# A change to a kernel

A Trainium2 kernel in raw Bass. Each change is traced through the code before it is run; then its result is given, and at the end why.

## The inputs

From the reference program:

~~~python
D_MODEL = 2048
BATCH = 1
SEQ = 256
DEPTH = 1
HEAD_DIM = 128
N_HEADS_TOTAL = D_MODEL // HEAD_DIM
N_HEADS_A = N_HEADS_TOTAL // 2
N_HEADS_B = N_HEADS_TOTAL - N_HEADS_A
DIFF_QK_DIM = HEAD_DIM // 2
WIDTH_A = N_HEADS_A * HEAD_DIM
WIDTH_B = N_HEADS_B * HEAD_DIM
MIX_WIDTH = WIDTH_A + WIDTH_B
IN_PROJ_WIDTH = 3 * WIDTH_A + 3 * WIDTH_B
DILATED_PATTERNS = ((128, 1), (512, 4), (2048, 16))
D_FF = -(-8 * D_MODEL // (3 * 256)) * 256
ROPE_THETA = 10000.0
RMS_EPS = 1e-6
Q_BLOCK = 128
CHUNK = 64
ROPE_THETA_2 = 500000.0
N_MEM = 256
EPS = 1e-6
MLA_HEADS = 8
MLA_NOPE = 128
MLA_ROPE = 64
MLA_V = 128
MLA_Q_LORA = 512
MLA_KV_LORA = 256
DSA_HEADS = 8
DSA_HEAD_DIM = 128
DSA_ROT = DSA_HEAD_DIM // 4
IDX_HEADS = 16
IDX_DIM = 64
IDX_ROT = IDX_DIM // 4
TOPK_MAX = 256
X_HEADS = 4
X_HEAD_DIM = 128
D_FF_2 = 4 * D_MODEL
MIX_WIDTH_2 = MLA_HEADS * MLA_V + DSA_HEADS * DSA_HEAD_DIM
D_IN = int(sum(IN_SPLITS))
_drawn_inputs = setup_inputs
def setup_inputs(seed=0):
    out = dict(first_inputs(seed))
    for name, value in second_inputs(seed + 1).items():
        if name != "x":
            out[name + "_2"] = value
    return out
def setup_inputs(seed=0):
    import zlib
    import numpy as np
    out = dict(_drawn_inputs(seed))
    spreads = {}
    factors = {'g_out_a': 2.715,
     'lambda_q1': 2.81,
     'lambda_k1': 8.0,
     'lambda_q2': 8.0,
     'g_subln_b': 3.432,
     'g_mix_2': 2.994,
     'g_cq_2': 8.0,
     'g_ckv_2': 8.0,
     'g_cross_2': 8.0,
     'g_mem_2': 8.0,
     'g_mlp_2': 9.739,
     'g_final_2': 7.868}
    for name, (base, spread) in spreads.items():
        noise = np.random.default_rng([zlib.crc32(name.encode()), seed]).standard_normal(out[name].shape)
        drawn = base * np.exp(spread * noise) if base else spread * noise
        out[name] = __import__('jax').numpy.asarray(drawn.astype(out[name].dtype))
    for name, factor in factors.items():
        out[name] = (out[name] * factor).astype(out[name].dtype)
    return out
~~~

## The kernel

This version passes the check below. Parts that the changes do not touch are left out, as marked.

~~~python
import numpy as np
import concourse.bass as bass
from concourse import mybir
F32 = mybir.dt.float32
F32R = mybir.dt.float32r
I32 = mybir.dt.int32
ALU = mybir.AluOpType
ACT = mybir.ActivationFunctionType
AX = mybir.AxisListType.X
P = 128
S = 256
MT = S // P
D = 2048
KD = D // P
# ... lines 15 to 19 left out
EPS = 1e-6
# ... lines 21 to 53 left out
class Signal:
    def __init__(self, sem, step=1):
        self.sem, self.step, self.n, self.values, self.counted = sem, step, 0, {}, False
    def next(self, *name):
        self.n += self.step
        self.values[name] = self.n
        return self.sem, self.step
    def at(self, *name):
        return self.sem, self.values[name] if self.counted else 1
    def now(self):
        return self.sem, self.n
# ... lines 65 to 69 left out
def build(nc, a, out):
# ... lines 71 to 85 left out
    x = sb("x_res", "x", 0, [MT, D])
    h_hi = sb("h_hi", "h", 0, [KD, S], F32R)
    h_lo = sb("h_lo", "h", 16 * KB, [KD, S], F32R)
    acc = [sb(f"ada_acc{i}", "acc", 8 * KB * i, [D]) for i in range(2)]
# ... lines 90 to 104 left out
    mhalf = small("minus_half", [16])
    sil = small("silu_c", [KD])
    sq = small("sum_of_squares", [32])
    sq2 = small("root_mean_square", [32])
# ... lines 109 to 118 left out
    norm_x = [sb(f"norm_x{m}", "big", 8 * KB * m, [D]) for m in range(MT)]
# ... lines 120 to 122 left out
    gate_row = sb("gate_row", "big", 50 * KB, [D])
# ... lines 124 to 143 left out
    post_tmp = [sb(f"post_tmp{m}", "big", (24 + 8 * m) * KB, [D]) for m in range(MT)]
# ... lines 145 to 147 left out
    memt = sb("mem_rows", "h", 16 * KB, [MT, D])
    mem_hi = sb("mem_hi", "big", 24 * KB, [KD, S], F32R)
    mem_lo = sb("mem_lo", "big", 40 * KB, [KD, S], F32R)
    junk_m = sb("junk_m", "big", 16 * KB, [D])
    kx = sb("cross_k", "big", 56 * KB, [MT, 512])
    work1 = [sb(f"w1_{n}", "big", (48 + o) * KB, [w]) for n, o, w in (("qT", 0, TILE), ("kT", 4, TILE), ("s0", 8, 512), ("s1", 10, TILE))]
# ... lines 154 to 173 left out
    work2 = [sb(f"w2_{n}", region, o * KB, [TILE]) for n, region, o in (("qT", "big", 40), ("kT", "big", 44), ("s0", "acc", 0), ("s1", "big", 48))]
    work3 = [sb(f"w3_{n}", "big", o * KB, [TILE]) for n, o in (("qT", 32), ("pT", 36), ("s0", 52), ("s1", 56))]
# ... lines 176 to 181 left out
    g_row = sb("g_final_rows", "acc", 0, [D])
# ... lines 183 to 307 left out
    s_v, s_a, s_g = signal("s_vector_own"), signal("s_scalar_own"), signal("s_pool_own")
# ... lines 309 to 312 left out
    s_sqs, s_rsq, s_nx, s_nxa = (signal(n) for n in ("s_squares", "s_root", "s_rows_v", "s_rows_a"))
# ... lines 314 to 334 left out
    for g in range(4):
        QT, KT = (w[:, :].rearrange("p (u n) -> p u n", u=4) for w in work1[:2])
        qk = lambda base, g=g: [(mu * S + m * P, proj[:, m, base + 512 * mu + P * g:base + 512 * mu + P * (g + 1)]) for mu in range(2) for m in range(MT)]
        units.append(dict(
            name=f"B{g}", p=1, par=g % 2, diff=True, normed=True, nkts=(1, 2), scale=64 ** -0.5, buf=work1, q=qk(3072), k=qk(4096),
# ... lines 340 to 343 left out
    for g in range(2):
        QT, KT = (w[:, :].rearrange("p (u n) -> p u n", u=4) for w in work1[:2])
        qk = lambda base, g=g: two(lambda i, m: (i * S + m * P, proj[:, m, base + (4 * g + i) * P:base + (4 * g + i + 1) * P]))
        units.append(dict(
            name=f"A{g}", p=1, par=g, diff=False, normed=True, nkts=(1, 2), scale=128 ** -0.5, buf=work1, q=qk(0), k=qk(1024),
# ... lines 349 to 353 left out
    for g in range(2):
        qk = lambda base, g=g: two(lambda i, m: (i * S + m * P, pj[:, m, base + (4 * g + i) * P:base + (4 * g + i + 1) * P]))
        units.append(dict(
            name=f"D{g}", p=1, par=g, diff=False, normed=False, nkts=(1, 2), scale=128 ** -0.5, buf=work2, q=qk(O_QD), k=qk(O_KD),
# ... lines 358 to 361 left out
    for g in range(2):
        qrv = qr[:, :, :, :].rearrange("p m h n -> p m (h n)")
        units.append(dict(
            name=f"M{g}", p=1, par=g, diff=False, normed=False, nkts=(1, 2), scale=192 ** -0.5, buf=work2,
# ... lines 366 to 373 left out
    CROSS = [dict(name=f"X{g}", g=g, bank=4 + 2 * g, scale=128 ** -0.5, qT=b[0], pT=(b[1], b[0]), sc=b[2:]) for g, b in enumerate((work2, work3))]
    mix_col = lambda k: k * P if k < 8 else 3072 + 512 * (k % 2) + P * ((k - 8) // 2)
    MIX_KTS = {"B0": range(8, 12), "B1": range(12, 16), "A0": range(0, 4), "A1": range(4, 8)}
    def mix_parts(kt):
        return (h_hi[:, kt, :], h_lo[:, kt, :]) if kt < 8 else (mixb_hi[:, kt - 8, :], mixb_lo[:, kt - 8, :])
    def mix_bank_parts(key, b):
        k = MIX_KTS[key][2 * b]
        both = (h_hi[:, k:k + 2, :], h_lo[:, k:k + 2, :]) if k < 8 else (mixb_hi[:, k - 8:k - 6, :], mixb_lo[:, k - 8:k - 6, :])
        return [part.rearrange("p k n -> p (k n)") for part in both]
    mix2_col = lambda kt: O_QI + kt * P if kt < 8 else O_QD + (kt - 8) * P
    def mix2_parts(kt, n=1):
        src, k = (mix0, kt) if kt < 4 else (mix1, kt - 4) if kt < 8 else ((h_hi, h_lo), kt)
        return [part[:, k:k + n, :].rearrange("p k n -> p (k n)") for part in src]
    def x_half(m, c):
        return x[:, m, c * TILE:(c + 1) * TILE]
    def y_half(name, m, c):
        b = BANKS[name][c][m]
        return ps[:, b:b + 2, :]
    def in_banks(ap):
        return ap.rearrange("p (b n) -> p b n", b=2)
    def root_slots(u):
        n = 4 if u["diff"] else 8
        return slice(16 + 8 * u["par"], 16 + 8 * u["par"] + n)
    def pair_of(u, t):
        b0 = 4 * u["p"] + 2 * t
        return ps[:, b0:b0 + 2, :]
    ROWS2 = [(0, "g_pre_attn"), (16, "g_pre_ffn"), (32, "g_mix_2"), (48, "g_cross_2"), (64, "g_mem_2"), (80, "g_mlp_2"),
             (96, "g_cq_2"), (100, "g_ckv_2"), (102, "g_post_ffn"), (118, "g_out_a"), (119, "g_subln_b")]
    def load_rows2(queue, signal, row, name):
        n = a[name].shape[1] // P
        queue.dma_start(vec2[row:row + n, :], a[name].rearrange("o (k n) -> (o k) n", n=P)).then_inc(*signal.next())
    def sync_program(Y):
        Y.dma_start(vec1[0:16, :], a["c"].rearrange("o (k n) -> (o k) n", n=P)).then_inc(*s_parc.next())
        Y.dma_start(ident[:, :], a["k_ident"]).then_inc(*s_parc.next())
        Y.dma_start(vec1[16:112, :], a["b_ada"].rearrange("o (k n) -> (o k) n", n=P)).then_inc(*s_par.next())
        Y.dma_start(vec1[112:128, :], a["g_post_attn"].rearrange("o (k n) -> (o k) n", n=P)).then_inc(*s_par.next())
        for f, (kind, i) in enumerate(fetches):
            r = f % RAW
            if f == 2:
                Y.dma_start(memt[:, :, :], a["mem_2"][0].rearrange("(m p) d -> p m d", p=P)).then_inc(*s_mem.next())
            if f == 6:
                Y.dma_start(x[:, :, :], a["x"][0].rearrange("(m p) d -> p m d", p=P)).then_inc(*s_x.next())
            if f >= RAW:
                was, j = fetches[f - RAW]
                if was == "w":
                    Y.wait_ge(*s_lo.at(j))
                else:
                    Y.wait_ge(*s_ada.at(j))
            if kind == "w":
                src, width = weights[i]
                dst = raw[r][:, 0:2 * width].rearrange("p (k n) -> p k n", k=src.shape[1]) if width else raw[r][:, :]
                if i in w_also:
                    also, c0 = w_also[i]
                    Y.dma_start(dst[:, :, c0:width], also).then_inc(*s_raw[r].next(f))
                    dst = dst[:, :, 0:c0]
            elif i < 64:
                _, c, kt = ADA[i]
                src = a["w_ada"][0][kt * P:(kt + 1) * P, 0:2 * D].rearrange("p (t n) -> p t n", t=2)[:, :, c * BANK:(c + 1) * BANK]
                dst = raw[r][:, :].rearrange("p (t n) -> p t n", t=2)
            else:
                part, kt, half = ADA[i]
                src = a["w_ada"][0][kt * P:(kt + 1) * P, part * D + half * TILE:part * D + (half + 1) * TILE]
                dst = raw[r][:, :]
            Y.dma_start(dst, src).then_inc(*s_raw[r].next(f))
        for m in range(MT):
            for c in range(2):
                Y.wait_ge(*(s_fin.at(m, c) if c else s_fina.at(m)))
                Y.dma_start(out[0, m * P:(m + 1) * P, c * TILE:(c + 1) * TILE], x[:, m, c * TILE:(c + 1) * TILE]).then_inc(*s_out.next(m, c))
        Y.wait_ge(*s_out.at(1, 1))
    def pool_program(G):
        G.memset(vec2[:, :], 0.0).then_inc(*s_vec2.next())
        G.memset(mhalf[:, :], -0.5).then_inc(*s_half.next())
        G.wait_ge(*s_vec2.at())
        for row, name in ROWS2[5:]:
            load_rows2(G, s_parg, row, name)
        G.dma_start(inv[:, :], a["k_inv"].to_broadcast([P, NROT])).then_inc(*s_park.next())
        for i, name in enumerate(("positions", "positions_2")):
            for m in range(MT):
                G.dma_start(posi[:, 2 * i + m:2 * i + m + 1], a[name].rearrange("o (m p) -> m p o", p=P)[m]).then_inc(*s_park.next())
        for i, name in enumerate(("lambda_q1", "lambda_k1", "lambda_q2", "lambda_k2")):
            G.dma_start(lamv[:, i, :], a[name].to_broadcast([P, 64])).then_inc(*s_parl.next())
        G.dma_start(causal[:, :], a["k_causal"]).then_inc(*s_parl.next())
        G.dma_start(chunk[:, :], a["k_chunk"]).then_inc(*s_parl.next())
        G.dma_start(dilated[:, :], a["k_dilated"]).then_inc(*s_parl.next())
        G.wait_ge(*s_half.at())
        def root(slot, n, scale, *name):
            G.tensor_scalar(sq2[:, slot:slot + n], sq[:, slot:slot + n], scale, EPS, ALU.mult, ALU.add).then_inc(*s_g.next())
            G.wait_ge(*s_g.now())
            G.tensor_tensor(sq2[:, slot:slot + n], sq2[:, slot:slot + n], mhalf[:, 0:n], ALU.pow).then_inc(*s_rsq.next(*name))
        def rows(name, slot):
            for m in range(MT):
                G.wait_ge(*s_sqs.at(name, m))
                root(slot + m, 1, 1.0 / D, name, m)
        rows("x", 0)
        rows("mem", 2)
        def own(ins):
            ins.then_inc(*s_g.next())
            G.wait_ge(*s_g.now())
        def head_factors(u):
            f, r = sq2[:, root_slots(u)], rden[u["par"]][:, 0:8:2] if u["diff"] else rden[u["par"]][:, :]
            G.wait_ge(*s_pr.at(u["name"], 1))
            own(G.tensor_tensor(f, r, r, ALU.mult))
            G.wait_ge(*s_sqs.at(u["name"]))
            own(G.tensor_tensor(f, f, sq[:, root_slots(u)], ALU.mult))
            own(G.tensor_scalar(f, f, 1.0 / P, EPS, ALU.mult, ALU.add))
            own(G.tensor_tensor(f, f, mhalf[:, 0:4 if u["diff"] else 8], ALU.pow))
            G.tensor_tensor(f, f, r, ALU.mult).then_inc(*s_rsq.next(u["name"]))
        def rows_of_halves(name, slots):
            for m in range(MT):
                s0, s1 = slots[0] + m, slots[1] + m
                for c in range(2):
                    G.wait_ge(*s_sqs.at(name, m, c))
                own(G.tensor_tensor(sq[:, s0:s0 + 1], sq[:, s0:s0 + 1], sq[:, s1:s1 + 1], ALU.add))
                root(s0, 1, 1.0 / D, name, m)
        for name in STARTS:
            head_factors(U[name])
        rows_of_halves("y_attn", (2, 4))
        rows_of_halves("ffn", (0, 6))
        rows_of_halves("y_ffn", (2, 4))
        rows_of_halves("mix", (X_SLOT["mix"], X_SLOT["mix"] + 2))
        for i, n in ((1, 256), (0, 512)):
            for m in range(MT):
                G.wait_ge(*s_sqs.at("latent", m, i))
                root(2 * m + i, 1, 1.0 / n, "latent", m, i)
        for name in ("cross", "mlp", "final"):
            rows_of_halves(name, (X_SLOT[name], X_SLOT[name] + 2))
    def tensor_program(T):
        def transposes(bank, items):
            for col, src in items:
                ins = T.transpose(ps[:, bank + col // BANK, col % BANK:col % BANK + P], src, ident[:, :])
            return ins
        def products(dst, ah, al, bh, bl, first, last):
            T.matmul(dst, ah, bh, start=first, stop=False)
            T.matmul(dst, al, bh, start=False, stop=False)
            return T.matmul(dst, ah, bl, start=False, stop=last)
        def col_tile(n, j, nk, b0, hi, lo, between=None):
            width = weights[n][1]
            T.wait_ge(*s_lo.at(n))
            wh, wl = whi[n % SPLIT], wlo[n % SPLIT]
            for kk in range(2):
                k, c = 2 * j + kk, slice(kk * width, (kk + 1) * width)
                for m in range(MT):
                    c_m = slice(m * P, (m + 1) * P)
                    ins = products(ps[:, b0 + m, 0:width], hi[:, k, c_m], lo[:, k, c_m], wh[:, c], wl[:, c], k == 0, k == nk - 1)
                    if kk == 1 and m == 1:
                        ins.then_inc(*s_mm.next(n))
                    if between:
                        between(2 * kk + m)
        def half_tile(name, n, half, hi, lo, ms, first, last, columns=(0, 1)):
            wh, wl = whi[n % SPLIT], wlo[n % SPLIT]
            for m in ms:
                for i in columns:
                    c, c_m = slice(i * BANK, (i + 1) * BANK), slice(m * P, (m + 1) * P)
                    ins = products(ps[:, BANKS[name][half][m] + i, :], hi[:, c_m], lo[:, c_m], wh[:, c], wl[:, c], first, last)
            return ins
        def row_ends(name, n0, nk, parts, between=None, ready=None):
            ends = range(2 * nk - 4, 2 * nk)
            for c in ends:
                if ready:
                    ready(c)
                T.wait_ge(*s_lo.at(n0 + c))
                ins = half_tile(name, n0 + c, 1, *parts(c), (0,), c == nk, c == 2 * nk - 1)
            ins.then_inc(*s_y.next(name, 0))
            if between:
                between()
            for c in ends:
                half_tile(name, n0 + c, 1, *parts(c), (1,), c == nk, c == 2 * nk - 1).then_inc(*s_mm.next(n0 + c))
        def ring_stage(name, n0, nk, hook):
            parts = lambda c: (src_hi[c % 4], src_lo[c % 4])
            for c in range(2 * nk - 4):
                hook(c)
                T.wait_ge(*s_srcl.at(name, c))
                T.wait_ge(*s_lo.at(n0 + c))
                half_tile(name, n0 + c, c // nk, *parts(c), range(MT), c % nk == 0, c % nk == nk - 1).then_inc(*s_mm.next(n0 + c))
            row_ends(name, n0, nk, parts, None, lambda c: T.wait_ge(*s_srcl.at(name, c)))
        def x_transposes(i, g, m):
            b = X_BANKS[i][g][0]
            for k in range(4):
                ins = T.transpose(ps[:, b + k // 2, (k % 2) * S + m * P:(k % 2) * S + (m + 1) * P], x[:, m, (4 * g + k) * P:(4 * g + k + 1) * P], ident[:, :])
            ins.then_inc(*s_nt.next(i, g, m))
        def second_blocks(i, j):
            if j == 0:
                for m in range(MT):
                    T.wait_ge(*s_xa.at(i - 1, m, 1))
                T.wait_ge(*s_hl.at(i, 3))
            if j < 2:
                for m in range(MT):
                    x_transposes(i, 2 + j, m)
        def ada_sums(part, bank, quarters=(0, 1, 2, 3)):
            for q in quarters:
                if q == 0:
                    T.wait_ge(*s_ada.at(PART_AT[part] + 31))
                for k in range(4 * q, 4 * q + 4):
                    ins = T.matmul(ps[:, bank, k:k + 1], acc[ACC_OF[part]][:, k * P:(k + 1) * P], one[:, :], start=True, stop=True)
                if q == 3:
                    ins.then_inc(*s_adat.next(part))
        def ada_block_sums(c, q):
# ... lines 571 to 732 left out
        for v in range(28):
# ... lines 734 to 759 left out
            if v == 27:
                T.wait_ge(*s_sqs.at("y_attn", 0, 0))
# ... lines 762 to 842 left out
        def heads_2(name, t):
# ... lines 844 to 857 left out
            if step == 8 and name[0] == "D":
# ... lines 859 to 1014 left out
    def scalar_program(A):
# ... lines 1016 to 1024 left out
        def square(src, slot, junk, *name):
            A.activation(junk, src, ACT.Square, accum_out=sq[:, slot:slot + 1]).then_inc(*s_sqs.next(*name))
        def post(b0, dst, width, *name):
            A.activation(dst, ps[:, b0:b0 + 2, 0:width], ACT.Copy).then_inc(*s_post.next(*name))
        def h_group(i, g, pairs, gain, shift, xT=None, halves=(0, 1)):
            for n in halves:
# ... lines 1031 to 1033 left out
                for kk in range(2):
                    kt = k + kk
                    src = xT[:, kt, :] if xT is not None else ps[:, pairs[g][n], kk * S:(kk + 1) * S]
                    if shift is None:
                        ins = A.activation(h_hi[:, kt, :], src, ACT.Copy, scale=gain[:, kt:kt + 1])
                    else:
                        ins = A.activation(h_hi[:, kt, :], src, ACT.Identity, scale=gain[:, kt:kt + 1], bias=shift[:, kt:kt + 1])
# ... lines 1041 to 1043 left out
                for kt in (k, k + 1):
                    if kt >= 8:
                        A.wait_ge(*s_hl.at(i, (kt - 8) // 2))
                    ins = A.activation(norm_f[:, kt % 8, :], xT[:, kt, :], ACT.Identity, scale=gain[:, kt:kt + 1], bias=shift[:, kt:kt + 1])
                ins.then_inc(*s_hh.next(i, k // 2))
        H_PAIRS = [(2, 3), (4, 5), (6, 7), (2, 3)]
        def norm(i, name, slot, n_next):
# ... lines 1051 to 1054 left out
            for m in range(MT):
                A.wait_ge(*s_rsq.at(name, m))
                A.activation(norm_x[m][:, TILE:], x[:, m, TILE:], ACT.Copy, scale=sq2[:, slot + m:slot + m + 1]).then_inc(*s_nxa.next(i, m))
# ... lines 1058 to 1062 left out
        def x_square(i, name, m, c, junk):
            A.wait_ge(*s_xa.at(i, m, c))
            A.wait_ge(*s_sqs.now())
            square(x_half(m, c), X_SLOT[name] + 2 * c + m, junk, name, m, c)
        def y_square(name, m, c, n0, nk, junk):
            A.wait_ge(*(s_mm.at(n0 + nk - 1) if c == 0 else s_y.at(name, 0) if m == 0 else s_mm.at(n0 + 2 * nk - 1)))
            A.wait_ge(*s_sqs.now())
            square(y_half(name, m, c), (2, 4)[c] + m, in_banks(junk), f"y_{name}", m, c)
        def scaled_post(b0, dst, width, root, *name):
            for m in range(MT):
                A.wait_ge(*s_rsq.at(root, m))
                ins = A.activation(dst[:, m, :], ps[:, b0 + m, 0:width], ACT.Copy, scale=sq2[:, X_SLOT[root] + m:X_SLOT[root] + m + 1])
            ins.then_inc(*s_post.next(*name))
        def unit_step(u, step):
# ... lines 1077 to 1088 left out
            elif step in (3, 4):
# ... lines 1090 to 1093 left out
                for i in range(4):
                    c = 4 * t + i
                    ins = A.activation(sc[:, i, :], sc[:, i, :], ACT.Exp, bias=nm[u["par"]][:, c:c + 1], scale=u["scale"], accum_out=den[u["par"]][:, c:c + 1])
# ... lines 1097 to 1104 left out
            elif step == 9 and u["normed"]:
                n_out = 2 if u["diff"] else 4
                for t in range(MT):
                    A.wait_ge(*s_o.at(name, t))
                    for i in range(n_out):
                        k = root_slots(u).start + n_out * t + i
                        ins = A.activation(sc1[:, (4 * t + i) * P:(4 * t + i + 1) * P], pair_of(u, t)[:, 0, i * P:(i + 1) * P], ACT.Square,
                                           accum_out=sq[:, k:k + 1])
                ins.then_inc(*s_sqs.next(name))
            elif step == 10 and u["diff"]:
                A.wait_ge(*s_rsq.at(name))
                for t in range(MT):
                    for i in range(2):
                        k = root_slots(u).start + 2 * t + i
                        ins = A.activation(u["out"](t)[:, i, :], pair_of(u, t)[:, 0, i * P:(i + 1) * P], ACT.Copy, scale=sq2[:, k:k + 1])
                    ins.then_inc(*s_oa.next(name, t))
        def mix_hi(key):
            A.wait_ge(*s_mixt.at(1, key))
            col = C_GSUB if key[0] == "B" else C_GOUT
            for b in range(2):
                A.activation(mix_bank_parts(key, b)[0], ps[:, MIX_AT[key][1] + b, :], ACT.Copy, scale=cols[:, col:col + 1]).then_inc(*s_mixa.next(1, key, b))
# ... lines 1126 to 1129 left out
        A.activation(sil_t[:, :], cols[:, 0:16], ACT.Exp, scale=-1.0).then_inc(*s_sile.next())
        A.wait_ge(*s_cols.at())
        for b in range(8):
            A.wait_ge(*s_memt.at(b // 2))
            for kk in range(2):
                kt = 2 * b + kk
                ins = A.activation(mem_hi[:, kt, :], ps[:, b, kk * S:(kk + 1) * S], ACT.Copy, scale=cols[:, C_GMEM + kt:C_GMEM + kt + 1])
# ... lines 1137 to 1140 left out
        def mem_post(b0, dst, name):
            for m in range(MT):
                A.wait_ge(*s_rsq.at("mem", m))
                ins = A.activation(dst[:, m, :], ps[:, b0 + m, :], ACT.Copy, scale=sq2[:, 2 + m:3 + m])
            ins.then_inc(*s_post.next(name))
        for n in range(40):
# ... lines 1147 to 1151 left out
            if n in (1, 2):
                A.wait_ge(*s_rsq.at("x", n - 1))
                A.activation(norm_x[n - 1][:, :], x[:, n - 1, :], ACT.Copy, scale=sq2[:, n - 1:n]).then_inc(*s_nxa.next("x", n - 1))
            if n in (2, 3):
                if n == 3:
                    A.wait_ge(*s_sqs.at("mem", 0))
# ... lines 1158 to 1215 left out
        for i in range(DFF1 // BANK):
# ... lines 1217 to 1223 left out
            for j in range(8):
                n = N_UP1[i] + j
                ahead(n + 3)
                if j == 1:
# ... lines 1228 to 1230 left out
                    A.activation(sg1[:, :, :], ps[:, 0:2, :], ACT.Exp, scale=-1.0).then_inc(*s_ge.next(i))
# ... lines 1232 to 1255 left out
        def post_2(x):
            kind, i, _, _, width = SLOTS2[x]
            b0 = 2 * (x % 2)
            if kind == "in2":
                for m in range(MT):
                    A.wait_ge(*s_rsq.at("mix", m))
                    factor = sq2[:, X_SLOT["mix"] + m:X_SLOT["mix"] + m + 1]
                    ins = A.activation(pj[:, m, W2_C[i]:W2_C[i] + width], ps[:, b0 + m, 0:width], ACT.Copy, scale=factor)
                    if i == 1:
                        ins = A.activation(pj[:, m, O_KI:IN2], ps[:, b0 + m, CKR:CKR + KIW], ACT.Copy, scale=factor)
# ... lines 1266 to 1285 left out
        def latent_square(m, i):
            c0, w = ((O_CQ, 512), (O_CKV, 256))[i]
            A.wait_ge(*s_post.now())
            A.wait_ge(*s_sqs.now())
            square(pj[:, m, c0:c0 + w], 2 * m + i, cq_junk[:, 0:w], "latent", m, i)
        def latents_hi(kind):
            A.wait_ge(*s_ltt.at(kind))
            for b, blocks in enumerate([(4, 5)] if kind == "kv" else [(0, 1), (2, 3)]):
                for k in blocks:
                    ins = A.activation(cq_hi[:, k, :], ps[:, 4 + b, (k % 2) * S:(k % 2 + 1) * S], ACT.Copy, scale=cols[:, C_GCQ + k:C_GCQ + k + 1])
# ... lines 1296 to 1348 left out
        def cross_exp(u, t):
            A.wait_ge(*s_ng.at(u["name"], t))
            for i in range(2):
                sc, c = u["sc"][t][:, i * S:(i + 1) * S], 2 * t + i
                ins = A.activation(sc, sc, ACT.Exp, bias=nm[u["g"]][:, c:c + 1], scale=u["scale"], accum_out=den[u["g"]][:, c:c + 1])
# ... lines 1354 to 1392 left out
        def relu(i):
# ... lines 1394 to 1396 left out
            for m in range(MT):
                A.wait_ge(*s_rsq.at("mlp", m))
                ins = A.activation(r2[i % 2][:, m, :], ps[:, 2 * (i % 2) + m, :], ACT.Relu, scale=sq2[:, X_SLOT["mlp"] + m:X_SLOT["mlp"] + m + 1])
# ... lines 1400 to 1420 left out
        for c in range(2 * nk - 3):
# ... lines 1422 to 1424 left out
            if c == 3:
                hidden_copy(15)
                A.wait_ge(*s_hide.at(2, 15))
                A.dma_start(g_row[:, :], a["g_final_2"].rearrange("(o d) -> o d", o=1).to_broadcast([P, D])).then_inc(*s_gfin.next())
# ... lines 1429 to 1433 left out
        for m in range(MT):
            A.wait_ge(*s_rsq.at("final", m))
            A.wait_ge(*s_fin.at("xg", m))
            A.activation(x_half(m, 0), xg[:, m, :], ACT.Copy, scale=sq2[:, X_SLOT["final"] + m:X_SLOT["final"] + m + 1]).then_inc(*s_fina.next(m))
    def vector_program(V):
# ... lines 1439 to 1444 left out
        def ada(i):
# ... lines 1446 to 1453 left out
            else:
                V.wait_ge(*s_ada.at(i - 2))
                V.scalar_tensor_tensor(dst, src, c, dst, ALU.mult, ALU.add).then_inc(*s_ada.next(i))
        def ada_block(i):
# ... lines 1458 to 1465 left out
            else:
                V.wait_ge(*s_ada.at(i - 2))
                V.scalar_tensor_tensor(dst, src, w, dst, ALU.mult, ALU.add).then_inc(*s_ada.next(i))
# ... lines 1469 to 1475 left out
        def first_gain(c):
            V.wait_ge(*s_adat.at("in", c))
            bank, k = 6 + c % 2, 4 * c
            V.tensor_tensor(mod[:, k:k + 4], ps[:, bank, 0:4], cols[:, C_BADA + k:C_BADA + k + 4], ALU.add)
            own(V.tensor_tensor(mod[:, 16 + k:20 + k], ps[:, bank, 4:8], cols[:, C_BADA + 16 + k:C_BADA + 20 + k], ALU.add))
            V.scalar_tensor_tensor(gsc[:, k:k + 4], mod[:, 16 + k:20 + k], 1.0, cols[:, C_GPRE + k:C_GPRE + k + 4], ALU.add, ALU.mult).then_inc(*s_gsc.next("in", c))
            V.wait_ge(*s_gsc.at("in", c))
        def own(ins):
            ins.then_inc(*s_v.next())
            V.wait_ge(*s_v.now())
        def modulation(part, bank):
            V.wait_ge(*s_adat.at(part))
            V.tensor_tensor(mod[:, part * 16:part * 16 + 16], ps[:, bank, 0:KD], cols[:, C_BADA + part * 16:C_BADA + part * 16 + 16], ALU.add).then_inc(*s_mod.next(part))
        def gain(part, gcol):
            V.wait_ge(*s_mod.at(part))
            V.scalar_tensor_tensor(gsc[:, :], mod[:, part * 16:part * 16 + 16], 1.0, cols[:, gcol:gcol + 16], ALU.add, ALU.mult).then_inc(*s_gsc.next(part))
            V.wait_ge(*s_gsc.at(part))
        def gate_diagonal(part, gcol, step):
            if step == 0:
                V.wait_ge(*s_mod.at(part))
                own(V.tensor_tensor(gsc[:, :], mod[:, part * 16:part * 16 + 16], cols[:, gcol:gcol + 16], ALU.mult))
# ... lines 1497 to 1499 left out
        def h_group(i, g, pairs, gain_, shift, xT=None):
            for n in range(2):
# ... lines 1502 to 1509 left out
                else:
                    for kt, src in srcs:
                        f = V.tensor_scalar(norm_f[:, kt % 8, :], src, gain_[:, kt:kt + 1], shift[:, kt:kt + 1], ALU.mult, ALU.add)
                    own(f)
# ... lines 1514 to 1516 left out
        def norm_rows(i, name, slot, n_next):
            for m in range(MT):
                V.wait_ge(*s_rsq.at(name, m))
                V.tensor_scalar(norm_x[m][:, 0:TILE], x[:, m, 0:TILE], sq2[:, slot + m:slot + m + 1], None, ALU.mult).then_inc(*s_nx.next(i, m))
# ... lines 1521 to 1524 left out
        def x_add(i, name, m, c, n0, nk):
            V.wait_ge(*(s_mm.at(n0 + nk - 1) if c == 0 else s_y.at(name, 0) if m == 0 else s_mm.at(n0 + 2 * nk - 1)))
            V.tensor_tensor(in_banks(x_half(m, c)), in_banks(x_half(m, c)), y_half(name, m, c), ALU.add).then_inc(*s_xa.next(i, m, c))
        def gate_first(name, m, dst):
            V.wait_ge(*s_sqs.at(f"y_{name}", m, 0))
            V.tensor_tensor(in_banks(dst), y_half(name, m, 0), in_banks(gate_row[:, 0:TILE]), ALU.mult).then_inc(*s_half0.next(name, m))
        def gate_rest(i, name, m, first):
            V.wait_ge(*s_sqs.at(f"y_{name}", m, 1))
            V.tensor_tensor(in_banks(post_tmp[m][:, TILE:]), y_half(name, m, 1), in_banks(gate_row[:, TILE:]), ALU.mult).then_inc(*s_yf.next(i, m))
            V.wait_ge(*s_rsq.at(f"y_{name}", m))
            V.wait_ge(*s_yf.at(i, m))
            V.wait_ge(*s_half0.at(name, m))
            for c in range(2):
                V.scalar_tensor_tensor(x_half(m, c), (first, post_tmp[m][:, TILE:])[c], sq2[:, 2 + m:3 + m], x_half(m, c), ALU.mult, ALU.add).then_inc(*s_xa.next(i, m, c))
        def rope_step(src, dst, heads, half, rot, m, tmp, step, *name):
# ... lines 1540 to 1550 left out
            elif step == 3:
                V.wait_ge(*s_v.now())
                V.tensor_tensor(d4[:, :, 0, :], t4[:, :, 0, :], u[0], ALU.subtract)
            else:
                V.tensor_tensor(d4[:, :, 1, :], t4[:, :, 1, :], u[1], ALU.add).then_inc(*s_rope.next(*name))
                V.wait_ge(*s_rope.at(*name))
        def unit_step(u, step):
            name, scale = u["name"], u["scale"]
            sc01 = u["buf"][2:]
            if step in (2, 3):
# ... lines 1561 to 1567 left out
                if u["mask"] is None:
                    own(V.tensor_copy(sc4, s_ps))
                else:
                    own(V.tensor_tensor(sc4, s_ps, u["mask"](t).unsqueeze(1).unsqueeze(1).to_broadcast([P, 2, 2, nk]), ALU.add))
                own(V.tensor_reduce(c, flat.rearrange("p (u n) -> p u n", u=4), AX, ALU.max))
                V.tensor_scalar(c, c, -scale, None, ALU.mult).then_inc(*s_ng.next(name, t))
            elif step == 5:
                for t in range(MT):
# ... lines 1576 to 1579 left out
                    if u["diff"]:
                        own(V.reciprocal(r, d))
                        own(V.scalar_tensor_tensor(r[:, 1:4:2], r[:, 1:4:2], lam[:, 3:4], d[:, 0:4:2], ALU.mult, ALU.mult))
                        for h in range(2):
                            ins = V.scalar_tensor_tensor(sc[:, 2 * h, :], sc[:, 2 * h + 1, :], r[:, 2 * h + 1:2 * h + 2], sc[:, 2 * h, :], ALU.mult, ALU.add)
# ... lines 1585 to 1588 left out
            elif step == (10 if u["normed"] else 9) and not u["diff"]:
                factors = sq2[:, root_slots(u)] if u["normed"] else rden[u["par"]][:, :]
                for t in range(MT):
                    V.wait_ge(*(s_rsq.at(name) if u["normed"] else s_o.at(name, t)))
# ... lines 1593 to 1606 left out
        def padded(c0, name, step, dst=None, bank=None):
            if step == 0:
                own(V.memset(pad[:, :, :, :], 0.0))
# ... lines 1610 to 1620 left out
        own(V.tensor_scalar(sil_t[:, :], sil_t[:, :], 1.0, None, ALU.add))
        own(V.reciprocal(sil_t[:, :], sil_t[:, :]))
# ... lines 1623 to 1628 left out
        own(V.tensor_copy(posf[:, :], posi[:, :]))
# ... lines 1630 to 1632 left out
        own(ins)
        for c in range(2):
# ... lines 1635 to 1637 left out
            own(V.tensor_scalar(rnd[:, :, :], ang[:, :, :], 1 / PI2, 0.25 * (1 - c), ALU.mult, ALU.add))
            own(V.tensor_scalar(rnd[:, :, :], rnd[:, :, :], MAGIC, None, ALU.add))
            own(V.tensor_scalar(rnd[:, :, :], rnd[:, :, :], -MAGIC, None, ALU.add))
            src, dst = ang[:, :, :], angr[:, c, :, :]
            for piece in (PI_A, PI_B, PI_C):
                own(V.scalar_tensor_tensor(dst, rnd[:, :, :], -piece, src, ALU.mult, ALU.add))
                src = dst
            if c == 0:
                own(V.tensor_scalar(dst, dst, np.pi / 2, None, ALU.add))
# ... lines 1647 to 1650 left out
        own(V.tensor_tensor(lamv[:, 0:4:2, :], lamv[:, 0:4:2, :], lamv[:, 1:4:2, :], ALU.mult))
        V.tensor_reduce(lam[:, 0:2], lamv[:, 0:4:2, :], AX, ALU.add).then_inc(*s_lam.next())
# ... lines 1653 to 1664 left out
        for n in range(40):
# ... lines 1666 to 1669 left out
            if n == 13:
                V.wait_ge(*s_lame.at())
                own(V.tensor_tensor(lam[:, 2:3], lam[:, 1:2], lam[:, 0:1], ALU.subtract))
                V.tensor_scalar(lam[:, 3:4], lam[:, 2:3], -(0.8 - 0.6), None, ALU.add)
# ... lines 1674 to 1684 left out
        def rope_group(g, m):
# ... lines 1686 to 1692 left out
            own(V.tensor_tensor(u[1], lo, sin.to_broadcast([P, 2, 4, 64]), ALU.mult))
            V.tensor_tensor(lo, t4[:, :, 0:8:2, :], u[0], ALU.subtract)
            V.tensor_tensor(hi, t4[:, :, 1:8:2, :], u[1], ALU.add).then_inc(*s_rope.next(f"A{g}", m))
# ... lines 1696 to 1740 left out
        for i in range(DFF1 // BANK):
# ... lines 1742 to 1751 left out
            for j in range(8):
                beat(N_UP1[i] + j)
                if j == 2:
                    V.wait_ge(*s_ge.at(i))
                    own(V.tensor_scalar(sg1[:, :, :], sg1[:, :, :], 1.0, None, ALU.add))
                if j == 3:
                    V.reciprocal(sg1[:, :, :], sg1[:, :, :]).then_inc(*s_v.next())
                if j == 4:
                    V.wait_ge(*s_v.now())
# ... lines 1761 to 1774 left out
        def indexer(m, b):
            nk = (m + 1) * P
            if b in (4, 6, 8, 10):
                g = b // 2 - 2
                V.wait_ge(*s_ixr.at(m, g))
                for i in range(4):
# ... lines 1781 to 1783 left out
                    else:
                        ins = V.scalar_tensor_tensor(score[:, 0:nk], rel[g % 2][:, i, 0:nk], w_h, score[:, 0:nk], ALU.mult, ALU.add)
                    if i < 3:
                        own(ins)
                ins.then_inc(*s_ixv.next(m, g))
                V.wait_ge(*s_ixv.at(m, g))
            if b == 11:
                own(V.memset(score[0:64, nk - 64:nk], DROPPED))
            if 11 <= b < 15:
                for r in (2 * b - 22, 2 * b - 21):
                    src = kept if r else score
                    own(V.max(m8[:, :], src[:, 0:nk]))
                    own(V.match_replace(kept[:, 0:nk], m8[:, :], src[:, 0:nk], TAKEN))
            if b == 14:
                own(V.tensor_scalar(selb[:, m, 0:nk], kept[:, 0:nk], (DROPPED + TAKEN) / 2, NEG, ALU.is_ge, ALU.mult))
        def latents(i, kind):
            for m in range(MT):
                c0, w = ((O_CQ, 512), (O_CKV, 256))[i]
                V.wait_ge(*s_rsq.at("latent", m, i))
                V.tensor_scalar(pj[:, m, c0:c0 + w], pj[:, m, c0:c0 + w], sq2[:, 2 * m + i:2 * m + i + 1], None, ALU.mult).then_inc(*s_ltv.next(m, kind))
# ... lines 1804 to 1821 left out
        def block_2(t):
# ... lines 1823 to 1838 left out
            if t == 2:
# ... lines 1840 to 1842 left out
                own(ins)
# ... lines 1844 to 1879 left out
        def cross_max(u, t):
            sc, c = u["sc"][t][:, 0:2 * S], nm[u["g"]][:, 2 * t:2 * t + 2]
            V.wait_ge(*s_sc.at(u["name"], t))
            own(V.tensor_copy(sc, ps[:, u["bank"] + t, :]))
            own(V.tensor_reduce(c, sc.rearrange("p (u n) -> p u n", u=2), AX, ALU.max))
            V.tensor_scalar(c, c, -u["scale"], None, ALU.mult).then_inc(*s_ng.next(u["name"], t))
# ... lines 1886 to 1943 left out
        for c in range(2 * nk - 2):
# ... lines 1945 to 1948 left out
            if c in (nk + 6, nk + 7):
                m = c - nk - 6
                V.wait_ge(*s_gfin.at())
                V.wait_ge(*s_sqs.at("final", m, 0))
# ... lines 1953 to 1955 left out
        for m in range(MT):
            V.wait_ge(*s_rsq.at("final", m))
            V.scalar_tensor_tensor(x_half(m, 1), x_half(m, 1), sq2[:, X_SLOT["final"] + m:X_SLOT["final"] + m + 1], g_row[:, TILE:], ALU.mult, ALU.mult).then_inc(*s_fin.next(m, 1))
    count_only = Counting()
    for program in (tensor_program, vector_program, scalar_program, pool_program, sync_program):
# ... lines 1961 to 1973 left out
def kernel(**inputs):
# ... lines 1975 to 1983 left out
    out = nc.dram_tensor("out_x", (1, S, D), F32, kind="ExternalOutput").ap()
# ... lines 1985 to 1987 left out
~~~

## The check

Each version is built for the chip and then run in the instruction-level simulator with its race detector on. The run must end, and the outputs must be finite and agree with the reference within bounds. A version can fail by a data race, a semaphore race, a deadlock, NaN or inf, wrong values, a read of memory that it has not written, or a refusal by the build. The simulator fills memory that was never written with NaN and refuses most reads of bytes that still belong to an earlier tile.

## Change 1, to the kernel above

~~~diff
--- before.py
+++ after.py
@@ -457,9 +457,7 @@
         G.dma_start(dilated[:, :], a["k_dilated"]).then_inc(*s_parl.next())
         G.wait_ge(*s_half.at())
         def root(slot, n, scale, *name):
-            G.tensor_scalar(sq2[:, slot:slot + n], sq[:, slot:slot + n], scale, EPS, ALU.mult, ALU.add).then_inc(*s_g.next())
-            G.wait_ge(*s_g.now())
-            G.tensor_tensor(sq2[:, slot:slot + n], sq2[:, slot:slot + n], mhalf[:, 0:n], ALU.pow).then_inc(*s_rsq.next(*name))
+            G.scalar_tensor_tensor(sq2[:, slot:slot + n], sq[:, slot:slot + n], EPS, mhalf[:, 0:n], ALU.add, ALU.pow).then_inc(*s_rsq.next(*name))
         def rows(name, slot):
             for m in range(MT):
                 G.wait_ge(*s_sqs.at(name, m))
~~~

### Trace

1. The diff has one hunk, in `root` inside `pool_program`. Three lines go: a `tensor_scalar` computing `sq*scale + EPS` into `sq2` with an increment of `s_g`, the wait `G.wait_ge(*s_g.now())`, and a `tensor_tensor` computing `sq2 ** mhalf` with the increment of `s_rsq`. One line comes: `scalar_tensor_tensor(sq2, sq, EPS, mhalf, ALU.add, ALU.pow)` with the increment of `s_rsq`. Buffers touched are `sq`, `sq2` and `mhalf`; semaphores are `s_g` and `s_rsq`.

2. Semaphores. Does any count break? `s_g.next()` and `s_g.now()` are produced by the same Python calls, so the numbers shrink together. In `own`, `ins.then_inc(*s_g.next())` is followed by a wait for `s_g.now()`, which is the count of increments issued so far. In `rows_of_halves`, `own(...)` on `sq[:, s0:s0+1]` raises `s_g` and waits, then `root` reads the same column. That read stays ordered by the wait inside `own`. Each `root` still raises `s_rsq` exactly once under the same name, so the values seen by `s_rsq.at(name, m)` are unchanged. No wait is left without its increment.

3. Ordering of the new reads. `sq` in `rows("x", 0)`: `G.wait_ge(*s_sqs.at("x", m))` stands before it. `mhalf` is written by `G.memset(mhalf[:, :], -0.5)` with `s_half`, and `G.wait_ge(*s_half.at())` precedes the definition and every call of `root`. The slice `mhalf[:, 0:1]` lies inside the 16 columns. Writes to `sq2`: slots 0, 1, 2 and 3 are rewritten in later calls, such as `rows_of_halves("ffn", (0, 6))`. The old write to those bytes came after the same external waits, with only the `s_g` wait between them. Did that wait protect against readers on other engines? It waited only for a Pool instruction, so reader ordering rests on `s_sqs` as before.

4. Could the removed wait have ordered Pool against Pool? The previous `root` write to `sq2[:, slot]` and the next one touch different columns within one name, for instance 0 then 1. Between names, slots 2 and 3 are written under "mem", then under "y_attn" after its `own` calls. The Pool writes under "mem" were observed by the ScalarE wait in `mem_post` long before `s_sqs.at("y_attn", m, c)`. That path closes the same-engine rewrite.

5. Operand legality. The operands are `[128, 1]` fp32 views in SBUF with an immediate scalar. The engine is Pool, and no `scalar_tensor_tensor` on Pool appears in the printed lines; Pool uses `tensor_scalar` and `tensor_tensor`, and `ALU.pow` is already used there with `tensor_tensor`. The Trainium skill does not say that Pool refuses this form, so a refusal remains an open risk only.

6. Arithmetic. The form used elsewhere, `V.scalar_tensor_tensor(dst, src, c, dst, ALU.mult, ALU.add)`, is (in0 op0 scalar) op1 in1. The new line is therefore (sq + EPS) ** -0.5. The parameter `scale` no longer appears in the body. Callers pass `1.0 / D` = 1/2048 for "x", "mem", "y_attn", "ffn", "mix" and others, and `1.0 / n` = 1/256 or 1/512 for the latents. Is the division made up elsewhere? `square` runs `A.activation(junk, src, ACT.Square, accum_out=sq[...])` with no scale, so `sq` holds the raw sum of squares.

7. Size of the error. For a row with mean square 1, `sq` = 2048. The old result is 1/sqrt(1 + 1e-6), about 1. The new one is 1/sqrt(2048), about 0.0221, a factor of 45.25 too small. For the latents the factors are sqrt(512) = 22.6 and sqrt(256) = 16.

8. Does a later normalisation cancel it? "final" is the last one: `V.scalar_tensor_tensor(x_half(m, 1), x_half(m, 1), sq2[...], g_row[:, TILE:], ALU.mult, ALU.mult)` goes straight to `out`, and the first half takes the same factor in `A.activation(x_half(m, 0), xg[:, m, :], ACT.Copy, scale=sq2[...])`. Nothing follows that would restore 45.25. Every output element is about 45 times too small, even where the earlier layers are unharmed.

9. Does NaN or infinity come first? `sq` is a nonnegative sum and EPS is added, so the base is positive and the power is finite. Smaller factors shrink the normed rows and thus the attention scores, and the exponentials subtract the row maximum. SiLU exponents take `scale=-1.0` on smaller values. No overflow is suggested.

10. Weighing. The ordering places close by `s_half`, `s_sqs` and `own`. The lost `scale` is certain on every schedule and reaches the output undiluted through "final". A build refusal of the Pool operation is possible but unsupported by anything printed. The forecast is a run that ends with finite, wrong values.

Verdict before the run: it gives wrong values (chance of passing: 2 in 100).

### Result

The version was refused by the build.

~~~text
ValueError: I-20083: Engine Pool is invalid for TensorScalarPtr instruction. Must be DVE. A scalar_tensor_tensor runs only on the Vector engine (DVE), and the compiler refuses the program. Use nc.vector.scalar_tensor_tensor
  line 1965, in build: pool_program(nc.gpsimd)
  line 465, in pool_program: rows("x", 0)
  line 464, in rows: root(slot + m, 1, 1.0 / D, name, m)
  line 460, in root: G.scalar_tensor_tensor(sq2[:, slot:slot + n], sq[:, slot:slot + n], EPS, mhalf[:, 0:n], ALU.add, ALU.pow).then_inc(*s_rsq.next(*name))
~~~

## Why change 1 failed

Another version passed the same check. Against the failing version:

~~~diff
--- before.py
+++ after.py
@@ -457,7 +457,9 @@
         G.dma_start(dilated[:, :], a["k_dilated"]).then_inc(*s_parl.next())
         G.wait_ge(*s_half.at())
         def root(slot, n, scale, *name):
-            G.scalar_tensor_tensor(sq2[:, slot:slot + n], sq[:, slot:slot + n], EPS, mhalf[:, 0:n], ALU.add, ALU.pow).then_inc(*s_rsq.next(*name))
+            G.tensor_scalar(sq2[:, slot:slot + n], sq[:, slot:slot + n], scale, EPS, ALU.mult, ALU.add).then_inc(*s_g.next())
+            G.wait_ge(*s_g.now())
+            G.tensor_tensor(sq2[:, slot:slot + n], sq2[:, slot:slot + n], mhalf[:, 0:n], ALU.pow).then_inc(*s_rsq.next(*name))
         def rows(name, slot):
             for m in range(MT):
                 G.wait_ge(*s_sqs.at(name, m))
@@ -479,10 +481,11 @@
         def rows_of_halves(name, slots):
             for m in range(MT):
                 s0, s1 = slots[0] + m, slots[1] + m
-                for c in range(2):
-                    G.wait_ge(*s_sqs.at(name, m, c))
-                own(G.tensor_tensor(sq[:, s0:s0 + 1], sq[:, s0:s0 + 1], sq[:, s1:s1 + 1], ALU.add))
-                root(s0, 1, 1.0 / D, name, m)
+                G.wait_ge(*s_sqs.at(name, m, 0))
+                own(G.tensor_scalar(sq[:, s0:s0 + 1], sq[:, s0:s0 + 1], 1.0 / D, EPS, ALU.mult, ALU.add))
+                G.wait_ge(*s_sqs.at(name, m, 1))
+                own(G.tensor_scalar(sq2[:, s0:s0 + 1], sq[:, s1:s1 + 1], 1.0 / D, sq[:, s0:s0 + 1], ALU.mult, ALU.add))
+                G.tensor_tensor(sq2[:, s0:s0 + 1], sq2[:, s0:s0 + 1], mhalf[:, 0:1], ALU.pow).then_inc(*s_rsq.next(name, m))
         for name in STARTS:
             head_factors(U[name])
         rows_of_halves("y_attn", (2, 4))
~~~

The message names the rule: "Engine Pool is invalid for TensorScalarPtr instruction. Must be DVE", with the gloss that a `scalar_tensor_tensor` runs only on the Vector engine. The change put exactly that operation on the Pool queue: `G.scalar_tensor_tensor(sq2[:, slot:slot + n], sq[:, slot:slot + n], EPS, mhalf[:, 0:n], ALU.add, ALU.pow)`, where `G` is `nc.gpsimd`. The traceback shows the first call that meets it, `rows("x", 0)` reaching `root(slot + m, 1, 1.0 / D, name, m)`. The rule comes from the message.

Hunk 1 of the repair removes the cause. It returns to a `G.tensor_scalar` with `ALU.mult, ALU.add`, a wait on `s_g`, and a `G.tensor_tensor` with `ALU.pow`, all forms that the passing kernel builds on Pool. That is a cure, since the refused instruction is gone.

The same hunk brings back `scale`, which the changed line had dropped. That second fault was never run: the build stopped before any value was computed.

On a chip. The build refuses this version, so no program exists and nothing reaches a chip.

The trace in hindsight. Step 5 stood at the right place and let it go. It noted that "no `scalar_tensor_tensor` on Pool appears in the printed lines" and then left the refusal as "an open risk only", and step 10 ranked it below the arithmetic as "unsupported by anything printed". The printed code did carry a hint: every other `scalar_tensor_tensor` is issued on `V`, while `head_factors` on Pool spells its chain out as `tensor_tensor` and `tensor_scalar` calls with an `own` wait after each but the last. That pattern hints at a limit of the engine, though it does not prove one. A refusal also precedes any value, so it ranks first once granted.

Steps 6 to 8 read the arithmetic correctly: `scale` is unused, and 1/2048 lost gives a factor of about 45.25. The passing version does not have this fault, as hunk 1 uses `scale` again and hunk 2, through which "final" passes, multiplies both half sums by `1.0 / D`. Step 4 also holds: ScalarE waits for `s_rsq` under "mem" in `mem_post`, and the `s_sqs` counts under "y_attn" that Pool waits for before it rewrites slot 2 are raised by ScalarE in `y_square`.

To carry over. When a change fuses Pool instructions into one `scalar_tensor_tensor`, check first whether that instruction is allowed on Pool at all, before weighing its arithmetic: the build accepts it only on the Vector engine.
